# A change to a kernel

A Trainium2 kernel in Tile. Each change is traced through the code before it is run; then its result is given, and at the end why.

## The inputs

From the reference program:

~~~python
D_MODEL = 1024
BATCH = 1
SEQ = 1024
DEPTH = 1
GDN_HEADS = 8
GDN_HEAD_DIM = 128
GDN_WIDTH = GDN_HEADS * GDN_HEAD_DIM
CONV_K = 5
GLA_HEADS = 4
GLA_KEY_DIM = D_MODEL // 2
GLA_VAL_DIM = D_MODEL
GLA_HEAD_K = GLA_KEY_DIM // GLA_HEADS
GLA_HEAD_V = GLA_VAL_DIM // GLA_HEADS
GLA_GATE_RANK = 16
GLA_GATE_NORMALIZER = 16.0
CHUNK = 64
NORM_EPS = 1e-6
IN_SIZES = [
    3 * GDN_WIDTH,
    GDN_WIDTH,
    GDN_HEADS,
    GDN_HEADS,
    GDN_HEADS,
    GDN_HEADS,
    GLA_KEY_DIM,
    GLA_KEY_DIM,
    GLA_VAL_DIM,
    GLA_VAL_DIM,
    GLA_GATE_RANK,
    GLA_GATE_RANK,
    D_MODEL,
    D_MODEL,
]
N_IN = int(sum(IN_SIZES))
IN_SPLITS = [int(s) for s in np.cumsum(IN_SIZES)[:-1]]
kernel_name = "bidir_gdn_gla_gated_hybrid"
_drawn_inputs = setup_inputs
def setup_inputs(seed: int = 0) -> dict:
    key = jax.random.key(seed)
    ks = jax.random.split(key, 20)
    L, D = DEPTH, D_MODEL
    def nrm(k, shape, scale):
        return jax.random.normal(k, shape, jnp.float32) * scale
    def dt_bias(k):
        u = jax.random.uniform(k, (L, GDN_HEADS), jnp.float32)
        dt = jnp.exp(u * (math.log(0.1) - math.log(0.001)) + math.log(0.001))
        return dt + jnp.log(-jnp.expm1(-dt))
    def a_log(k):
        return jnp.log(jax.random.uniform(k, (L, GDN_HEADS), jnp.float32, 1.0, 16.0))
    return {
        "x": nrm(ks[0], (BATCH, SEQ, D), 1.0),
        "ln_pre_w": 1.0 + nrm(ks[1], (L, D), 0.02),
        "w_in": nrm(ks[2], (L, D, N_IN), D ** -0.5),
        "conv_w": nrm(ks[3], (L, CONV_K, 3 * GDN_WIDTH), CONV_K ** -0.5),
        "a_log_fwd": a_log(ks[4]),
        "a_log_bwd": a_log(ks[5]),
        "dt_bias_fwd": dt_bias(ks[6]),
        "dt_bias_bwd": dt_bias(ks[7]),
        "gdn_norm_w": 1.0 + nrm(ks[8], (L, GDN_HEAD_DIM), 0.02),
        "w_proj_gdn": nrm(ks[9], (L, GDN_WIDTH, D), GDN_WIDTH ** -0.5),
        "gk_w2_fwd": nrm(ks[10], (L, GLA_GATE_RANK, GLA_KEY_DIM), GLA_GATE_RANK ** -0.5),
        "gk_b2_fwd": nrm(ks[11], (L, GLA_KEY_DIM), 0.01),
        "gk_w2_bwd": nrm(ks[12], (L, GLA_GATE_RANK, GLA_KEY_DIM), GLA_GATE_RANK ** -0.5),
        "gk_b2_bwd": nrm(ks[13], (L, GLA_KEY_DIM), 0.01),
        "gla_norm_w": 1.0 + nrm(ks[14], (L, GLA_HEAD_V), 0.02),
        "w_proj_gla": nrm(ks[15], (L, GLA_VAL_DIM, D), GLA_VAL_DIM ** -0.5),
        "w_out": nrm(ks[16], (L, D, D), D ** -0.5),
        "ln_post_w": 1.0 + nrm(ks[17], (L, D), 0.02),
    }
def setup_inputs(seed=0):
    import zlib
    import numpy as np
    out = dict(_drawn_inputs(seed))
    spreads = {}
    factors = {'gdn_norm_w': 21.851,
     'gk_b2_fwd': 25.664,
     'gk_b2_bwd': 26.59,
     'gla_norm_w': 23.866,
     'ln_post_w': 12.016}
    for name, (base, spread) in spreads.items():
        noise = np.random.default_rng([zlib.crc32(name.encode()), seed]).standard_normal(out[name].shape)
        drawn = base * np.exp(spread * noise) if base else spread * noise
        out[name] = __import__('jax').numpy.asarray(drawn.astype(out[name].dtype))
    for name, factor in factors.items():
        out[name] = (out[name] * factor).astype(out[name].dtype)
    return out
~~~

## The kernel

This version passes the check below. Parts that the changes do not touch are left out, as marked.

~~~python
from contextlib import ExitStack, contextmanager
import concourse.bass as bass
import concourse.tile as tile
from concourse import mybir
from concourse._compat import with_exitstack
from concourse.act_sets import SETS
F32 = mybir.dt.float32
F32R = mybir.dt.float32r
AF = mybir.ActivationFunctionType
ALU = mybir.AluOpType
P = 128
T = 1024
D = 1024
NT = T // P
KD = D // P
KH = KD // 2
HA = 8
HB = 4
EPS = 1e-6
C_Z = 3072
C_AB = 4096
C_QB = 4128
C_KB = 4640
C_VB = 5152
C_GB = 6176
C_R = 7200
C_GA = 7232
C_GBT = 8256
WRAW, WSPLIT, XS, XP = 2, 4, 4, 3
A_ORDER = (1, 0, 2)
X_POOL = (1, 3, 5, 7)
LO_POOL = "azqv"
GA_AHEAD, GA_HEAD = 2, 2
GDN_FILL = [0, 0, 0, 0, 0, 0, 0, 13]
GLA_FILL = [1, 1, 1]
EXP_LN = [t.name for t in SETS].index("natural_log_exp_and_others")
SILU = [t.name for t in SETS].index("silu_and_others")
SQRT = [t.name for t in SETS].index("sqrt_and_others")
P_HEAD = 100000
P_Z = 115000
P_Y = 10000
P_DT = 12000
P_FILL = 10000000
CONSTS = {}
def const_array():
    import numpy as np
    k = np.arange(P)[:, None]
    i = np.arange(P)[None, :]
    f = lambda m: m.astype(np.float32)
    parts = {}
    parts["ident"] = f(k == i)
    parts["iu"] = f(k <= i)
    parts["il"] = f(k >= i)
    parts["su"] = f(k > i)
    parts["sl"] = f(k < i)
    cf = np.where(i >= 64, f((k >= 64) & (k <= i)), -f((k > i) & (k <= 63)))
    cb = np.where(i < 64, f((k >= i) & (k <= 63)), -f((k >= 64) & (k < i)))
    lo, hi = f(k <= 63), f(k >= 64)
    parts["cf"] = np.concatenate([cf, lo[:, :1], hi[:, :1]], 1) / 16.0
    parts["cb"] = np.concatenate([cb, hi[:, :1], lo[:, :1]], 1) / 16.0
    p = np.arange(P)
    half = (p % 32) // 16
    r = np.arange(32)[None, :, None]
    s = np.arange(16)[None, None, :]
    parts["yinit"] = f(r == 2 * s + half[:, None, None]).reshape(P, 512)
    off = 0
    for n, a in parts.items():
        CONSTS[n] = (off, a.shape[1])
        off += a.shape[1]
    return np.ascontiguousarray(np.concatenate(list(parts.values()), 1), dtype=np.float32)
@with_exitstack
def layer_kernel(
    ctx: ExitStack,
    tc: tile.TileContext,
    x, ln_pre_w, w_in, conv_w, a_log_fwd, a_log_bwd, dt_bias_fwd, dt_bias_bwd,
    gdn_norm_w, w_proj_gdn, gk_w2_fwd, gk_b2_fwd, gk_w2_bwd, gk_b2_bwd,
    gla_norm_w, w_proj_gla, w_out, ln_post_w, consts, out,
):
    nc = tc.nc
    x, out, w_in = x[0], out[0], w_in[0]
    w_proj_gdn, w_proj_gla, w_out = w_proj_gdn[0], w_proj_gla[0], w_out[0]
    conv_w = conv_w[0]
    PS = bass.MemoryType.PSUM
    const = ctx.enter_context(tc.tile_pool(name="const", bufs=1))
    small = ctx.enter_context(tc.tile_pool(name="small", bufs=2))
    wpool = ctx.enter_context(tc.tile_pool(name="wpool", bufs=2))
    gpool = ctx.enter_context(tc.tile_pool(name="gpool", bufs=2))
    hpool = ctx.enter_context(tc.tile_pool(name="hpool", bufs=1))
    dram = ctx.enter_context(tc.tile_pool(name="dram", bufs=1, space=bass.MemoryType.DRAM))
    pj = ctx.enter_context(tc.tile_pool(name="pj", bufs=2, space=PS))
    pg = ctx.enter_context(tc.tile_pool(name="pg", bufs=2, space=PS))
    psc = ctx.enter_context(tc.tile_pool(name="psc", bufs=1, space=PS))
    pacc = ctx.enter_context(tc.tile_pool(name="pacc", bufs=1, space=PS))
    @contextmanager
    def at(priority):
        before = tc.cur_priority
        tc.cur_priority = priority
        yield
        tc.cur_priority = before
    def bank(pool, tag, name):
        return pool.tile([P, 512], F32, tag=tag, name=name)
    def pool_mul(o, a, b):
        nc.vector.tensor_tensor(o, a, b, op=ALU.mult)
    def pool_add(o, a, b):
        nc.vector.tensor_tensor(o, a, b, op=ALU.add)
    def half(t):
        return slice(t * 512, t * 512 + 512)
    def by128(t):
        return t.rearrange("p (n i) -> p n i", i=P)
    def mm3(ps, lh, ll, rh, rl, n):
        steps = [(a, b, k) for k in range(n) for a, b in ((lh, rh), (lh, rl), (ll, rh))]
        for s, (a, b, k) in enumerate(steps):
            nc.tensor.matmul(ps, lhsT=a(k), rhs=b(k), start=(s == 0), stop=(s == len(steps) - 1))
    gdn_w = const.tile([P, 1], F32, name="gdn_w")
    gla_w = const.tile([P, 2], F32, name="gla_w")
    eps_t = {}
    for n, e in (("e6", EPS), ("eq", EPS * EPS * P), ("one", 1.0)):
        eps_t[n] = const.tile([P, 1], F32, name=f"eps_{n}")
        nc.gpsimd.memset(eps_t[n], e)
    hh = [hpool.tile([P, KD, 512], F32R, name=f"hh{i}") for i in range(2)]
    hl = [hpool.tile([P, KD, 512], F32R, name=f"hl{i}") for i in range(2)]
    oa_d, ob_d = (dram.tile([P, KD, T], F32, name=f"o{n}_d") for n in "ab")
    eg_d = dram.tile([2, HA, T], F32, name="eg_d")
    cr_d = dram.tile([HA, 2, T], F32, name="cr_d")
    z_d = dram.tile([P, HA, T], F32, name="z_d")
    r_d = dram.tile([32, T], F32, name="r_d")
    r3_d = dram.tile([2, 3, 17, T], F32, name="r3_d")
    w3_d = dram.tile([2, 3, 17, HB, 2, P], F32, name="w3_d")
    gt_d = [dram.tile([P, KD, T], F32, name=f"gt_d{i}") for i in range(2)]
    def split(src, hi, lo):
        nc.scalar.copy(hi, src)
        nc.vector.tensor_tensor(lo, src, hi.bitcast(F32), op=ALU.subtract)
    def load_w(src, cols, name, g):
        n = sum(w for _, w, _ in cols)
        kn = 512 // n
        raw = wpool.tile([P, kn, n], F32, tag="wraw", name=f"raw_{name}_{g}", bufs=WRAW)
        v = src.rearrange("(k p) n -> p k n", p=P)[:, g * kn:(g + 1) * kn]
        for c, w, to in cols:
            nc.sync.dma_start(raw[:, :, to:to + w], v[:, :, c:c + w])
        hi = wpool.tile([P, kn, n], F32R, tag="whi", name=f"hi_{name}_{g}", bufs=WSPLIT)
        lo = wpool.tile([P, kn, n], F32R, tag="wlo", name=f"lo_{name}_{g}", bufs=WSPLIT)
        i = nc.scalar.copy(hi, raw)
        if name == "sm":
            tc.keep_in_program_order(i)
        if name[0] in LO_POOL:
            nc.gpsimd.tensor_tensor(lo, raw, hi.bitcast(F32), op=ALU.subtract)
        else:
# ... lines 148 to 153 left out
    def plan_gates(place, n):
        gate_at[place] = [left.pop(0) for _ in range(min(n, len(left)))]
        plan.extend(gate_of(i) for i in gate_at[place])
# ... lines 157 to 175 left out
    def load_ahead():
        while len(loaded) < min(used[0] + WSPLIT, len(halves)):
            n_, src_, cols_, g_ = halves[len(loaded)]
            loaded.append(load_w(src_, cols_, n_, g_))
    def next_w(name, g):
        u = used[0]
        assert halves[u][0] == name and halves[u][3] == g, (halves[u], name)
        load_ahead()
        used[0] += 1
        return loaded[u]
# ... lines 186 to 200 left out
    def piece(ps, hi, lo, src, th, g, kn, cols=slice(0, 512)):
        for k in range(kn):
            kk = g * kn + k
            for a, b in ((hi, src[0]), (hi, src[1]), (lo, src[0])):
                nc.tensor.matmul(ps[:, cols], lhsT=a[:, k, :], rhs=b[th][:, kk, cols],
                                 start=kk == 0 and a is hi and b is src[0],
                                 stop=kk == KD - 1 and a is lo)
    def project(name, evac, src=None):
        ps = [bank(pj, "pj", f"pj_{name}_{th}") for th in range(2)]
        for g in range(2):
            hi, lo = next_w(name, g)
            for th in range(2):
                piece(ps[th], hi, lo, src or (hh, hl), th, g, KH)
        for th in range(2):
            evac(th, ps[th])
    def in_steps(name, ps, gn):
        w = [next_w(name, g) for g in range(gn)]
        def step(th, cols):
            for g in range(gn):
                piece(ps[th], *w[g], (hh, hl), th, g, KD // gn, cols)
        return [lambda th=th, c=c: step(th, slice(c, c + 256)) for th in range(2) for c in (0, 256)]
    def project_out(name, dst):
        def evac(th, ps):
            for c in range(2):
                g_ = gpool.tile([P, 256], F32, tag="gt", name=f"g{name}_{th}_{c}")
                nc.scalar.copy(g_, ps[:, 256 * c:256 * c + 256])
                nc.sync.dma_start(dst[:, half(th)][:, 256 * c:256 * c + 256], g_)
        project(name, evac)
    def gates(place):
        for i in gate_at[place]:
            project_out(f"t{i}", gt_d[i // KD][:, i % KD])
    mconst_cm = tc.tile_pool(name="mconst", bufs=1)
    mconst = mconst_cm.__enter__()
    o_y, _ = CONSTS["yinit"]
    o_c, _ = CONSTS["cf"]
    call = mconst.tile([P, CONSTS["su"][0]], F32, name="call")
    cw = mconst.tile([P, 24, 5], F32, name="cw")
    def cst(n):
        o, w = CONSTS[n]
        return call[:, o:o + w]
    ident = cst("ident")
    mask = (cst("iu"), cst("il"))
    oi, _ = CONSTS["iu"]
    mask2 = call[:, oi:oi + 256].rearrange("p (d i) -> p d i", d=2)
    def table(n):
        tc.keep_in_program_order(nc.scalar.add_instruction(mybir.InstLoadActFuncSet(
            name=nc.get_next_instruction_name(), engine=mybir.EngineType.Activation, ins=[], outs=[],
            act_func_set_id=n)))
    def exp_ln_table():
        table(EXP_LN)
    table(SQRT)
    with tc.tile_pool(name="xpool", bufs=2) as xpool:
        xt = [xpool.tile([P, D], F32, tag="xt", name=f"xt{t}", bufs=NT) for t in range(NT)]
        wpre = xpool.tile([P, D], F32, tag="wpre", name="wpre", bufs=1)
        cwn = xpool.tile([5, 3 * D], F32, name="cwn", tag="cwn", bufs=1)
        for t in range(4):
            nc.sync.dma_start(xt[t], x[t * P:(t + 1) * P, :])
            if t == 0:
                nc.sync.dma_start(wpre, ln_pre_w.broadcast_to([P, D]))
                nc.sync.dma_start(call, consts[:, :CONSTS["su"][0]])
        r_x = {}
        def stats(t):
            sq = xpool.tile([P, D], F32, tag="xq", name=f"sq{t}")
            ss, r = (xpool.tile([P, 1], F32, tag=n, name=f"{n}{t}", bufs=NT) for n in ("ssx", "rx"))
            i = nc.scalar.activation(sq, xt[t], AF.Square, accum_out=ss)
            if t < 4:
                tc.keep_in_program_order(i)
            tc.keep_in_program_order(nc.scalar.activation(r, ss, AF.Sqrt, bias=eps_t["e6"][:, 0:1], scale=1.0 / D))
            nc.vector.reciprocal(r, r)
            r_x[t] = r
        pts = {}
        def scaled(t):
            xs = xpool.tile([P, D], F32, tag="xs", name=f"xs{t}", bufs=XS)
            if t in X_POOL:
                nc.gpsimd.tensor_tensor(xs, xt[t], wpre, op=ALU.mult)
                nc.vector.tensor_scalar(xs, xs, r_x[t], None, op0=ALU.mult)
            else:
                nc.vector.scalar_tensor_tensor(xs, xt[t], r_x[t], wpre, op0=ALU.mult, op1=ALU.mult)
            pts[t] = [bank(*((psc, f"s{g}") if t % 2 else (pg, "g")), f"pt{t}_{g}") for g in range(2)]
            for g in range(2):
                for j in range(4):
                    k = 4 * g + j
                    nc.tensor.transpose(pts[t][g][:, j * P:(j + 1) * P], xs[:, k * P:(k + 1) * P], ident)
        def halves_of(t):
            for g in range(2):
                sl = (slice(None), slice(4 * g, 4 * g + 4), slice((t % 4) * P, (t % 4 + 1) * P))
                split(by128(pts[t][g]), hh[t // 4][sl], hl[t // 4][sl])
        for t in range(4):
            stats(t)
        load_ahead()
        for t in range(4):
            scaled(t)
            if t > 0:
                halves_of(t - 1)
        for t in range(4, NT):
            nc.sync.dma_start(xt[t], x[t * P:(t + 1) * P, :])
        nc.sync.dma_start(cwn, conv_w)
        nc.sync.dma_start(gdn_w, gdn_norm_w.rearrange("a p -> p a"))
        nc.sync.dma_start(gla_w, gla_norm_w.rearrange("a (e p) -> p (a e)", p=P))
        halves_of(3)
        for t in range(4, NT):
            stats(t)
            scaled(t)
            if t > 4:
                halves_of(t - 1)
        halves_of(NT - 1)
        ps_sm = [pacc.tile([64, 512], F32, tag=f"o{th}", name=f"pj_sm_{th}") for th in range(2)]
        ps_a = [bank(pj, "pj", f"pj_first_{th}") for th in range(2)]
        sm_steps = in_steps("sm", ps_sm, 1)
        a_steps = in_steps(f"a{A_ORDER[0]}_0", ps_a, 2)
        for i in range(4):
            sm_steps[i]()
            if i < 2:
                a_steps[i]()
        pcw = bank(pg, "g", "pcw")
        for t in range(24):
            nc.tensor.transpose(pcw[:, 5 * t:5 * t + 5], cwn[:, t * P:(t + 1) * P], ident[:5, :5])
        nc.vector.tensor_copy(cw, pcw[:, :120].rearrange("p (t k) -> p t k", k=5))
    SC = [P, 2, HA, NT]
    be = mconst.tile(SC, F32, name="be")
    nb = mconst.tile(SC, F32, name="nb")
    ev = mconst.tile([P, 2, 3, HA, NT], F32, name="ev")
    nE = mconst.tile(SC, F32, name="nE")
    def scan_gates(pool):
        ta_, tb_, tc_ = (pool.tile([P, 512], F32, tag="t2", name=f"scr{i}", bufs=4) for i in range(3))
        part = lambda t, o, n: t[:, o * P:(o + n) * P]
        v4 = lambda t: t.rearrange("p (d h n) -> p d h n", h=HA, n=NT)
        alog = tc_[:, 0:2 * HA].rearrange("p (d h) -> p d h", h=HA)
        dtb = tc_[:, 2 * HA:4 * HA].rearrange("p (d h) -> p d h", h=HA)
        for d, (al, dt) in enumerate(((a_log_fwd, dt_bias_fwd), (a_log_bwd, dt_bias_bwd))):
            nc.scalar.dma_start(alog[:, d, :], al.broadcast_to([P, HA]))
            nc.scalar.dma_start(dtb[:, d, :], dt.broadcast_to([P, HA]))
        smT = pool.tile([64, T], F32, tag="osq", name="smT", bufs=1)
        stl = pool.tile([P, 2, P], F32, tag="stl", name="stl", bufs=1)
        nc.scalar.dma_start(stl, consts[:, CONSTS["su"][0]:CONSTS["su"][0] + 2 * P].rearrange("p (d i) -> p d i", d=2))
        mid = pool.tile([P, 2, 130], F32, tag="t2", name="mid", bufs=4)
        nc.scalar.dma_start(mid, consts[:, o_c:o_c + 260].rearrange("p (d i) -> p d i", d=2))
        strict = [stl[:, d] for d in range(2)]
        ones = part(tb_, 3, 1)
        nc.gpsimd.memset(ones, 1.0)
        for th in range(2):
            nc.vector.tensor_copy(smT[:, half(th)], ps_sm[th])
        nc.sync.dma_start(r_d, smT[0:32])
        pab = bank(pg, "g", "pab")
        for n in range(NT):
            nc.tensor.transpose(pab[:, n * 32:(n + 1) * 32], smT[32:64, n * P:(n + 1) * P], ident[32:64, 32:64])
        ab = v4(part(ta_, 0, 2))
        nc.vector.tensor_copy(ab, pab[:, :256].rearrange("p (n q h) -> p q h n", q=4, h=HA))
        fl = lambda t: t.rearrange("p d h n -> p (d h n)")
        exp_ln_table()
        av = v4(part(tb_, 0, 1))
        nc.vector.tensor_tensor(av, ab[:, 0:2], dtb.unsqueeze(3).broadcast_to(SC), op=ALU.add)
        sp = v4(part(tb_, 1, 1))
        lb = v4(part(tc_, 1, 1))
        for o, v in ((sp, av), (lb, ab[:, 2:4])):
            nc.scalar.activation(o, v, AF.Abs)
            nc.scalar.activation(o, o, AF.Exp, scale=-1.0)
            nc.scalar.activation(o, o, AF.Ln, bias=eps_t["one"][:, 0:1])
        nc.vector.scalar_tensor_tensor(fl(sp), fl(av), 0.0, fl(sp), op0=ALU.max, op1=ALU.add)
        nc.vector.scalar_tensor_tensor(fl(lb), fl(ab[:, 2:4]), 0.0, fl(lb), op0=ALU.min, op1=ALU.subtract)
        nc.scalar.activation(be, lb, AF.Exp)
        nc.scalar.activation(alog, alog, AF.Exp)
        lg = v4(part(tb_, 2, 1))
        nc.vector.tensor_tensor(lg, sp, alog.unsqueeze(3).broadcast_to(SC), op=ALU.mult)
        nc.vector.tensor_scalar(lg, lg, -1.0, None, op0=ALU.mult)
        psg = bank(pg, "g", "psg")
        for d in range(2):
            rhs = lg[:, d].rearrange("p h n -> p (h n)")
            for q, m in enumerate((mask[d], strict[d], ones)):
                o = (d * 3 + q) * 64
                nc.tensor.matmul(psg[:, o:o + 64], lhsT=m, rhs=rhs, start=True, stop=True)
            o = 384 + d * 64
            nc.tensor.matmul(psg[:, o:o + 64], lhsT=mid[:, d, :P], rhs=rhs, start=True, stop=True)
        nc.scalar.activation(ev, psg[:, :384].rearrange("p (d q h n) -> p d q h n", d=2, q=3, h=HA), AF.Exp)
        nc.vector.tensor_scalar(nE, ev[:, :, 0], -1.0, None, op0=ALU.mult)
        cm = part(ta_, 0, 1)
        nc.vector.tensor_scalar(cm, psg[:, 384:512], 16.0, None, op0=ALU.mult)
        nc.vector.tensor_tensor(fl(nb), fl(lb), cm, op=ALU.subtract)
        peg = bank(pg, "g", "peg")
        for d in range(2):
            nc.tensor.transpose(peg[:64, d * P:(d + 1) * P], ev[:, d, 0].rearrange("p h n -> p (h n)"), ident)
            nc.tensor.transpose(peg[:64, (2 + d) * P:(3 + d) * P], cm[:, d * 64:d * 64 + 64], ident)
        eg = pool.tile([64, 4, P], F32, tag="t2", name="eg", bufs=4)
        nc.vector.tensor_copy(eg.rearrange("p d i -> p (d i)"), peg[:64])
        for d in range(2):
            nc.sync.dma_start(eg_d[d].rearrange("h (n i) -> (h n) i", i=P), eg[:, d])
            for h in range(HA):
                nc.sync.dma_start(cr_d[h, d].rearrange("(n i) -> n i", i=P), eg[h * NT:(h + 1) * NT, 2 + d])
    def finish(o_ps, wcol, rs, zs, o, dst, kc):
        pool_mul(zs, rs, zs)
        for sl, ps in o_ps:
            nc.vector.scalar_tensor_tensor(o[:, sl], ps, wcol, zs[:, sl], op0=ALU.mult, op1=ALU.mult)
        nc.sync.dma_start(dst[:, kc], o)
    def rs_of(sq, pair, lhsT, eps, name, banks):
        for i, b in enumerate(banks):
            pm = bank(*b, f"pm_{name}_{i}")
            if pair is None:
                nc.tensor.matmul(pm, lhsT=lhsT, rhs=sq[:, half(i)], start=True, stop=True)
            else:
                split(sq[:, half(i)], *pair)
                nc.tensor.matmul(pm, lhsT=lhsT, rhs=pair[0], start=True, stop=False)
                nc.tensor.matmul(pm, lhsT=lhsT, rhs=pair[1], start=False, stop=True)
            nc.scalar.activation(sq[:, half(i)], pm, AF.Ln, bias=eps_t[eps][:, 0:1])
        return nc.scalar.activation(sq, sq, AF.Exp, scale=-0.5)
    U = 2 * NT
    FW, BW = slice(0, NT), slice(NT, U)
    B32 = lambda b: slice(32 * b, 32 * b + 32)
    H64 = (slice(0, 64), slice(64, 128))
    def gdn_project(h, pool):
        a = [pool.tile([P, T], F32, tag=f"a{j}", name=f"{'qkv'[j]}{h}", bufs=2) for j in range(3)]
        silu = lambda t: tc.keep_in_program_order(nc.scalar.activation(t, t, AF.Silu))
        for j in A_ORDER:
            xp = pool.tile([P, T + 4], F32, tag="xp", name=f"xp{j}_{h}", bufs=XP)
            nc.gpsimd.memset(xp[:, 0:2], 0.0)
            nc.gpsimd.memset(xp[:, T + 2:T + 4], 0.0)
            evac = lambda th, ps: nc.scalar.copy(xp[:, 2 + th * 512:2 + th * 512 + 512], ps)
            if h == 0 and j == A_ORDER[0]:
                evac(0, ps_a[0])
                for i in range(2, 4):
                    a_steps[i]()
                evac(1, ps_a[1])
            else:
                project(f"a{j}_{h}", evac)
            ct = j * 8 + h
            if j == 0:
                nc.scalar.mul(a[j], xp[:, 0:T], cw[:, ct, 0:1])
            else:
                nc.vector.tensor_scalar(a[j], xp[:, 0:T], cw[:, ct, 0:1], None, op0=ALU.mult)
            for k in range(1, 5):
                nc.vector.scalar_tensor_tensor(a[j], xp[:, k:k + T], cw[:, ct, k:k + 1], a[j], op0=ALU.mult, op1=ALU.add)
            if h == 0 and j == A_ORDER[0]:
                table(SILU)
                silu(a[j])
                exp_ln_table()
        if h == 0:
            table(SILU)
            for j in A_ORDER[1:]:
                silu(a[j])
            exp_ln_table()
            with at(P_FILL):
                project_out("z0", z_d[:, 0])
            return a
        project_out(f"z{h}", z_d[:, h])
        zs[h - 1] = gdn_z(h - 1, pool)
        table(SILU)
        for t in a + [zs[h - 1]]:
            silu(t)
        exp_ln_table()
        return a
    zs = {}
    def gla_stacks(pool):
        t2 = lambda n, dt=F32: pool.tile([64, 512], dt, tag="t2", name=n, bufs=4)
        w2 = t2("w2")
        nc.gpsimd.memset(w2, 0.0)
        zero = t2("zero")
        nc.gpsimd.memset(zero, 0.0)
        for d, (w, b) in enumerate(((gk_w2_fwd, gk_b2_fwd), (gk_w2_bwd, gk_b2_bwd))):
            nc.sync.dma_start(w2[32 * d:32 * d + 16, :], w[0])
            nc.sync.dma_start(w2[32 * d + 16:32 * d + 17, :], b)
        wh, wl = t2("w2h", F32R), t2("w2l", F32R)
        split(w2, wh, wl)
        heads = lambda t: t.rearrange("r (h c) -> r h c", h=HB)
        for d in range(2):
            rows = slice(32 * d, 32 * d + 17)
            for i, w in enumerate((wh, wh, wl)):
                nc.sync.dma_start(w3_d[d, i, :, :, d], heads(w[rows].bitcast(F32)))
                nc.sync.dma_start(w3_d[d, i, :, :, 1 - d], heads(zero[0:17]))
        for th in range(2):
            r = t2(f"r{th}")
            nc.gpsimd.memset(r, 1.0)
            for d in range(2):
                nc.sync.dma_start(r[32 * d:32 * d + 16], r_d[16 * d:16 * d + 16, half(th)])
            rh, rl = t2(f"r{th}h", F32R), t2(f"r{th}l", F32R)
            split(r, rh, rl)
            for d in range(2):
                for i, a in enumerate((rh, rl, rh)):
                    nc.sync.dma_start(r3_d[d, i, :, half(th)], a[32 * d:32 * d + 17].bitcast(F32))
    def gdn_z(h, pool):
        z = pool.tile([P, T], F32, tag="zs", name=f"zs{h}", bufs=1)
        nc.sync.dma_start(z, z_d[:, h])
        return z
    def gdn_decay(h, pool):
        dt = pool.tile([P, U, P], F32, tag="dt", name=f"dt{h}", bufs=2)
        nc.sync.dma_start(dt.rearrange("p u i -> p (u i)"),
                          cr_d[h:h + 1].rearrange("h d t -> h (d t)").broadcast_to([P, 2 * T]))
        for d in range(2):
            s = 1 - 2 * d
            us = slice(d * NT, (d + 1) * NT)
            nc.gpsimd.affine_select(dt[:, us], dt[:, us], pattern=[[0, NT], [s, P]], compare_op=ALU.is_ge,
                                    fill=-1e30, base=0, channel_multiplier=-s)
        return dt
    def gdn_inverse(h, pool, sm, qkv, dt):
        qT, kT, vT = qkv
        t2 = lambda n, shape: pool.tile(shape, F32, tag="t2", name=f"{n}{h}", bufs=4)
        ktok = pool.tile([P, T], F32, tag="ktok", name=f"ktok{h}", bufs=2)
        vtok = vT
        n2 = sm.tile([P, NT], F32, tag="n2", name=f"n2_{h}")
        for g in range(2):
            pk = bank(pg, "g", f"pk{h}_{g}")
            for j in range(4):
                n = 4 * g + j
                nc.tensor.transpose(pk[:, j * P:(j + 1) * P], kT[:, n * P:(n + 1) * P], ident)
            nc.scalar.copy(ktok[:, half(g)], pk)
            for j in range(4):
                n = 4 * g + j
                sq = pk[:, j * P:(j + 1) * P]
                nc.scalar.activation(sq, sq, AF.Square, accum_out=n2[:, n:n + 1])
        rk2 = sm.tile([P, NT], F32, tag="rk2", name=f"rk2_{h}")
        nk = sm.tile([P, NT], F32, tag="nk", name=f"nk_{h}")
        nc.vector.tensor_scalar(n2, n2, EPS, None, op0=ALU.add)
        nc.vector.reciprocal(rk2, n2)
        c1 = sm.tile([P, 2, NT], F32, tag="c1", name=f"c1_{h}")
        c2 = sm.tile([P, 2, NT], F32, tag="c2", name=f"c2_{h}")
        tc.keep_in_program_order(nc.scalar.activation(nk, n2, AF.Ln))
        bias = sm.tile([P, 2, NT], F32, tag="bias", name=f"bias_{h}")
        nc.vector.tensor_tensor(bias, nb[:, :, h], nk.unsqueeze(1).broadcast_to([P, 2, NT]), op=ALU.subtract)
        nc.vector.tensor_tensor(c1, be[:, :, h], rk2.unsqueeze(1).broadcast_to([P, 2, NT]), op=ALU.mult)
        nc.vector.tensor_tensor(c2, c1, ev[:, :, 1, h], op=ALU.mult)
        for g in range(2):
            for d in range(2):
                for n in range(4 * g, 4 * g + 4):
                    u = d * NT + n
                    nc.scalar.activation(dt[:, u], dt[:, u], AF.Exp, bias=bias[:, d, n:n + 1])
        um = pool.tile([P, U, P], F32, tag="um", name=f"um{h}", bufs=2)
        for g in range(2):
            pk = bank(pg, "g", f"pgr{h}_{g}")
            for j in range(4):
                ns = slice((4 * g + j) * P, (4 * g + j + 1) * P)
                nc.tensor.matmul(pk[:, j * P:(j + 1) * P], lhsT=kT[:, ns], rhs=kT[:, ns], start=True, stop=True)
            for d in range(2):
                us = slice(d * NT + 4 * g, d * NT + 4 * g + 4)
                nc.vector.tensor_tensor(um[:, us], by128(pk), dt[:, us], op=ALU.mult)
        ul = t2("ul", [P, 32, U])
        uc = t2("uc", [P, NT, 32])
        for b in range(4):
            nc.scalar.copy(ul[B32(b), :, FW], um[B32(b), FW, B32(b)].rearrange("p u i -> p i u"))
            nc.vector.transpose(uc[B32(b)], um[B32(b), BW, B32(b)])
        nc.vector.tensor_copy(ul[:, :, BW], uc.rearrange("p u i -> p i u"))
        ul2 = pool.tile([P, 32, 32], F32, tag="ul2", name=f"ulb{h}", bufs=1)
        nc.vector.transpose(ul2, ul.unsqueeze(2).broadcast_to([P, 32, 2, U]))
        yl = t2("yl", [P, 32, 16])
        nc.gpsimd.dma_start(yl.rearrange("p r s -> p (r s)"), consts[:, o_y:o_y + 512])
        for i in range(31, 0, -1):
            for par in range(2):
# ... lines 545 to 548 left out
                tmp = sm.tile([P, 31 * 8], F32, tag=f"tmp{par}", name=f"tmp{h}_{i}_{par}", bufs=1)
# ... lines 550 to 553 left out
                nc.vector.tensor_tensor(yv[:, 0:i], yv[:, 0:i], tv, op=ALU.subtract)
        yt = t2("yt", [P, 16, 32])
        nc.vector.tensor_copy(yt, yl.rearrange("p r s -> p s r"))
        yt2 = t2("ytb", [P, 16, 2, 16])
        nc.vector.transpose(yt2.rearrange("p s h u -> p (s h u)"), yt.rearrange("p s r -> p (s r)"))
        yq = t2("yq", [P, U, 32])
        nc.vector.tensor_copy(yq.rearrange("p u (s h) -> p s h u", h=2), yt2)
        xq = t2("xq", [P, U, 32])
        nc.vector.transpose(xq.rearrange("p u i -> p (u i)"), yq.rearrange("p u i -> p (u i)"))
        ysrc = lambda d: yq if d == 0 else xq
        xsrc = lambda d: xq if d == 0 else yq
        us_of = (FW, BW)
        for d in range(2):
            for b in range(4):
                nc.scalar.copy(um[B32(b), us_of[d], B32(b)], ysrc(d)[B32(b), us_of[d], :])
        xa = t2("xa", [P, NT, 64])
        nc.gpsimd.memset(xa, 0.0)
        nc.vector.tensor_copy(xa[B32(0), :, 0:32], xq[B32(0), FW, :])
# ... lines 572 to 576 left out
        for d in range(2):
            for a, e in pairs[d]:
                for n in range(NT):
                    u = d * NT + n
                    nc.tensor.matmul(p1[B32(e), n * 32:n * 32 + 32], lhsT=um[B32(a), u, B32(e)],
                                     rhs=xsrc(d)[B32(a), u, :], start=True, stop=True)
        p1s = t2("p1s", [P, NT, 32])
        nc.vector.tensor_scalar(p1s.rearrange("p n i -> p (n i)"), p1[:, :256], -1.0, None, op0=ALU.mult)
        py = bank(pg, "g", f"py_{h}")
        for d in range(2):
            for a, e in pairs[d]:
                for n in range(NT):
                    u = d * NT + n
                    nc.tensor.matmul(py[B32(a), n * 32:n * 32 + 32], lhsT=p1s[B32(e), n, :],
                                     rhs=um[B32(e), u, B32(e)], start=True, stop=True)
        px = bank(pg, "g", f"px_{h}")
        for d, e in ((0, 1), (1, 2)):
            for n in range(NT):
                u = d * NT + n
                nc.tensor.matmul(px[B32(e), n * 32:n * 32 + 32], lhsT=um[B32(e), u, B32(e)],
                                 rhs=p1s[B32(e), n, :], start=True, stop=True)
        v32 = lambda ps: ps[:, :256].rearrange("p (n i) -> p n i", i=32)
        for d in range(2):
# ... lines 600 to 604 left out
        for d in range(2):
            a, e = H64[d], H64[1 - d]
            for n in range(NT):
                nc.tensor.matmul(p2[e, n * 64:n * 64 + 64], lhsT=um[a, d * NT + n, e], rhs=xa[a, n, :],
                                 start=True, stop=True)
        p2s = t2("p2s", [P, NT, 64])
        nc.scalar.mul(p2s.rearrange("p n i -> p (n i)"), p2, -1.0)
        p3 = bank(pg, "g", f"p3_{h}")
        for d in range(2):
            a, e = H64[d], H64[1 - d]
            for n in range(NT):
                nc.tensor.matmul(p3[a, n * 64:n * 64 + 64], lhsT=p2s[e, n, :], rhs=um[e, d * NT + n, e],
                                 start=True, stop=True)
        for d in range(2):
            a, e = H64[d], H64[1 - d]
# ... lines 620 to 628 left out
        for g in range(2):
            pk = bank(pg, "g", f"pkq{h}_{g}")
            for j in range(4):
                ns = slice((4 * g + j) * P, (4 * g + j + 1) * P)
                nc.tensor.matmul(pk[:, j * P:(j + 1) * P], lhsT=kT[:, ns], rhs=qT[:, ns], start=True, stop=True)
            for d in range(2):
                us = slice(d * NT + 4 * g, d * NT + 4 * g + 4)
                nc.vector.tensor_tensor(dt[:, us], by128(pk), dt[:, us], op=ALU.mult)
        return dt, um, ktok, vtok, c2
    def gdn_scan(h, pool, sm, qkv, dt, um, ktok, vtok, c2):
        qT, kT, _ = qkv
        qes = []
        for d in range(2):
            qe = pool.tile([P, T], F32, tag="qe", name=f"qe{d}_{h}", bufs=2)
# ... lines 643 to 645 left out
        osq = pool.tile([P, T], F32, tag="osq", name=f"osq{h}", bufs=1)
        nc.scalar.activation(osq, qT, AF.Square, scale=P * EPS ** 0.5)
        po = [bank(pacc, f"o{g}", f"po{h}_{g}") for g in range(2)]
        po_n = lambda n: po[n // 4][:, (n % 4) * P:(n % 4 + 1) * P]
        S = [None, None]
# ... lines 651 to 655 left out
        def add_o(n, lhsT, rhs):
            b = n // 4
            count[b] += 1
            nc.tensor.matmul(po_n(n), lhsT=lhsT, rhs=rhs, start=count[b] == 1, stop=count[b] == len(todo[b]))
        for s in range(NT):
# ... lines 661 to 663 left out
            for d, n in un:
# ... lines 665 to 667 left out
                else:
                    nc.tensor.matmul(pc[d][:, 0:P], lhsT=kT[:, ns], rhs=S[d], start=True, stop=True)
                    r[d] = sm.tile([P, P], F32, tag=f"r{d}", name=f"r{h}_{d}_{s}", bufs=1)
                    nc.vector.scalar_tensor_tensor(r[d], pc[d][:, 0:P], nE[:, d, h, n:n + 1], vtok[:, ns],
                                                   op0=ALU.mult, op1=ALU.add)
            for d, n in un:
                nc.tensor.matmul(pc[d][:, P:2 * P], lhsT=um[:, d * NT + n], rhs=r[d], start=True, stop=True)
                if s < NT - 1:
                    vd[d] = sm.tile([P, P], F32, tag=f"vd{d}", name=f"vd{h}_{d}_{s}", bufs=1)
                    nc.vector.tensor_scalar(vd[d], pc[d][:, P:2 * P], c2[:, d, n:n + 1], None, op0=ALU.mult)
                vn[d] = sm.tile([P, P], F32, tag=f"vn{d}", name=f"vn{h}_{d}_{s}", bufs=1)
                nc.scalar.copy(vn[d], pc[d][:, P:2 * P])
            S0 = list(S)
            if s < NT - 1:
                for d, n in un:
                    ns = slice(n * P, (n + 1) * P)
                    nc.tensor.matmul(pc[d][:, 2 * P:3 * P], lhsT=ktok[:, ns], rhs=vd[d], start=True, stop=True)
                    S[d] = sm.tile([P, P], F32, tag=f"S{d}", name=f"S{h}_{d}_{s}")
                    if s == 0:
# ... lines 687 to 700 left out
        o = pool.tile([P, T], F32, tag="qe", name=f"o{h}", bufs=2)
# ... lines 702 to 706 left out
    with tc.tile_pool(name="gdn", bufs=1) as pool, tc.tile_pool(name="gdns", bufs=2) as sm:
        scan_gates(pool)
        o128 = mconst.tile([P, P], F32, name="o128")
        nc.gpsimd.memset(o128, 1.0 / 128)
        with at(P_HEAD):
            dt = gdn_decay(0, pool)
        qkv = gdn_project(0, pool)
        for h in range(HA):
            with at(P_HEAD * (h + 1) + P_Y):
                inv = gdn_inverse(h, pool, sm, qkv, dt)
            if h < HA - 1:
                with at(P_HEAD * (h + 1) + P_DT):
                    dt = gdn_decay(h + 1, pool)
            cur = qkv
            with at(P_FILL + P_HEAD * (h + 1)):
                if h < HA - 1:
                    qkv = gdn_project(h + 1, pool)
            with at(P_FILL + P_HEAD * (h + 1)):
                gates(("gdn", h))
# ... lines 726 to 731 left out
    def gla_project(h, pool):
        qk = [pool.tile([P, T], F32, tag=f"qk{j}", name=f"qk{j}_b{h}", bufs=1) for j in range(2)]
        project(f"q{h}", lambda th, ps: nc.scalar.mul(qk[0][:, half(th)], ps, P ** -0.5))
        project(f"k{h}", lambda th, ps: nc.vector.tensor_copy(qk[1][:, half(th)], ps))
        return qk
    def gla_values(h, pool):
        vt = pool.tile([P, NT, 256], F32, tag="vt", name=f"vt{h}", bufs=1)
        for th in range(2):
            def evac(b, ps):
                n = 4 * th + 2 * b
                (nc.scalar.copy, nc.vector.tensor_copy)[b](vt[:, n:n + 2].rearrange("p n e -> p (n e)"), ps)
            project_tokens(f"v{h}_{th}", th, evac)
        return vt
    def gla_gates(h, pool):
        gs = pool.tile([P, 2, T], F32, tag="gs", name=f"gs{h}", bufs=1)
        for e in range(2):
            project(f"g{h}_{e}", lambda th, ps: nc.scalar.copy(gs[:, e, half(th)], ps))
        return gs
    def gla_t8(h, pool, n):
        return pool.tile([P, U, P], F32, tag="t8", name=f"{n}{h}", bufs=4)
    def gla_decay(h, pool, sm, r3, w3):
        gk = gla_t8(h, pool, "gk")
        for g in range(4):
            pz = bank(pg, "g", f"pz{h}_{g}")
            for j in range(2):
                n = 2 * g + j
                nc.tensor.matmul(pz[:, j * 256:(j + 1) * 256], lhsT=r3[:, n * P:(n + 1) * P],
                                 rhs=w3[:, h * 256:(h + 1) * 256], start=True, stop=True)
            e = sm.tile([P, 512], F32, tag="ge", name=f"ge{h}_{g}")
            nc.scalar.activation(e, pz, AF.Abs)
# ... lines 762 to 766 left out
    def gla_keys(h, pool, sm, gk, qk, cg):
        qT, kT = qk
        qq, kk = gla_t8(h, pool, "qq"), gla_t8(h, pool, "kk")
        ex = sm.tile([P, U, 2], F32, tag="ex", name=f"ex{h}")
        for d in range(2):
            for n0, cnt in ((0, 3), (3, 3), (6, 2)):
                pc = bank(pg, "g", f"pc{h}_{d}_{n0}")
                pcv = pc[:, :cnt * 130].rearrange("p (u i) -> p u i", i=130)
                for j in range(cnt):
                    u = d * NT + n0 + j
                    nc.tensor.matmul(pcv[:, j, :], lhsT=gk[:, 2 * (n0 + j) + d], rhs=cg[:, d], start=True, stop=True)
                us = slice(d * NT + n0, d * NT + n0 + cnt)
                cs = slice(n0 * P, (n0 + cnt) * P)
                e1 = sm.tile([P, 3 * P], F32, tag="e1", name=f"e1_{h}_{d}_{n0}")
                e2 = sm.tile([P, 3 * P], F32, tag="e2", name=f"e2_{h}_{d}_{n0}", bufs=1)
# ... lines 782 to 788 left out
        cd = sm.tile([P, U], F32, tag="cd", name=f"cd{h}")
# ... lines 790 to 799 left out
        am = pool.tile([P, NT, P], F32, tag="am", name=f"am_b{h}", bufs=1)
        for g in range(4):
            pa = bank(pg, "g", f"pa{h}_{g}")
            pav = pa.rearrange("p (n d i) -> p n d i", n=2, d=2)
            for j in range(2):
                for d in range(2):
                    u = d * NT + 2 * g + j
                    nc.tensor.matmul(pav[:, j, d], lhsT=kk[:, u], rhs=qq[:, u], start=True, stop=True)
            ta = sm.tile([P, 2, 2, P], F32, tag="ta", name=f"ta{h}_{g}")
            nc.vector.tensor_tensor(ta, pav, mask2.unsqueeze(1).broadcast_to([P, 2, 2, P]), op=ALU.mult)
            pool_add(am[:, 2 * g:2 * g + 2], ta[:, :, 0], ta[:, :, 1])
        return qq, kk, cd, ktok, am
    def gla_scan(h, pool, sm, o256, vt, gs, qq, kk, cd, ktok, am):
        sb = pool.tile([P, U, 256], F32, tag="sb", name=f"sb{h}", bufs=1)
        for s in range(NT - 1):
            for d in range(2):
# ... lines 816 to 818 left out
                p_s = bank(psc, f"s{d}", f"psb{h}_{u}")
                nc.tensor.matmul(p_s[:, :256], lhsT=ktok[:, u], rhs=vt[:, n], start=True, stop=True)
                nc.scalar.mul(sb[:, nx], p_s[:, :256], cd[:, u:u + 1])
                if s > 0:
# ... lines 823 to 829 left out
        for g in range(2):
# ... lines 831 to 843 left out
            ob_tile = lambda e, n, dt=F32: pool.tile([P, 512], dt, tag=f"ob{e}", name=f"ob{h}_{g}_{n}", bufs=1)
            sq = [pool.tile([P, 512], F32, tag=f"sq{e}", name=f"sq{e}_{h}_{g}", bufs=1) for e in range(2)]
# ... lines 846 to 853 left out
    late_cm = tc.tile_pool(name="late", bufs=2 * GA_AHEAD, side="right")
    late = late_cm.__enter__()
    gates_a = []
    def gate_a(m, where, tag="ga", bufs=2 * GA_AHEAD):
        ga = []
        for th in range(2):
            g_ = where.tile([P, 512], F32, tag=tag, name=f"ga{m}_{th}", bufs=bufs)
            nc.sync.dma_start(g_, gt_d[0][:, m, half(th)])
            i = nc.scalar.activation(g_, g_, AF.Sigmoid)
            tc.keep_in_program_order(i)
            ga.append(g_)
        return ga
    with tc.tile_pool(name="gla", bufs=1) as pool, tc.tile_pool(name="glas", bufs=2) as sm:
        r3 = pool.tile([102, T], F32R, name="r3")
        nc.scalar.dma_start(r3.bitcast(F32), r3_d.rearrange("d i r t -> (d i r) t"))
        w3 = pool.tile([102, HB * 256], F32R, name="w3")
        nc.scalar.dma_start(w3.bitcast(F32), w3_d.rearrange("d i r h e c -> (d i r) (h e c)"))
        o256 = pool.tile([P, P], F32R, name="o256")
        one = gpool.tile([P, 256], F32, name="one", tag="gt")
        nc.gpsimd.memset(one, 1.0 / 256)
        nc.gpsimd.tensor_copy(o256, one[:, :P])
        cg = pool.tile([P, 2, 130], F32, name="cg")
        nc.scalar.dma_start(cg, consts[:, o_c:o_c + 260].rearrange("p (d i) -> p d i", d=2))
        for h in range(HB):
            if h == 0:
# ... lines 879 to 894 left out
        def load_pair(dst, src, pool, tag):
            for k in range(KD):
                for th in range(2):
                    st = pool.tile([P, 512], F32, tag=tag, name=f"st_{k}_{th}", bufs=2)
                    nc.scalar.dma_start(st, src[:, k, half(th)])
                    split(st, dst[0][th][:, k, :], dst[1][th][:, k, :])
        load_pair((hh, hl), oa_d, sm, "ge")
    mconst_cm.__exit__(None, None, None)
    fp = ctx.enter_context(tc.tile_pool(name="fp", bufs=1))
# ... lines 904 to 907 left out
        def evac_a(th, ps):
            with at(0):
                nc.vector.tensor_tensor(ga[th], ga[th], ps, op=ALU.mult)
            nc.sync.dma_start(gt_d[0][:, m, half(th)], ga[th])
        project(f"y0_{m}", evac_a)
    late_cm.__exit__(None, None, None)
    big = lambda n, dt=F32R: fp.tile([P, KD, 512], dt, tag="ob", name=n, bufs=4)
# ... lines 915 to 918 left out
    def load_wo(c, hi, lo):
        for k in range(KD):
            raw = wpool.tile([P, 512], F32, tag="wraw", name=f"raw_o{c}_{k}", bufs=WRAW)
            nc.sync.dma_start(raw, wov[:, k, c * 512:(c + 1) * 512])
            split(raw, hi[:, k, :], lo[:, k, :])
        wo[c] = hi, lo
    for m in range(KD):
        def evac_b(th, ps):
            ya = fp.tile([P, 512], F32, tag="ya", name=f"ya{m}_{th}", bufs=2)
            nc.sync.dma_start(ya, gt_d[0][:, m, half(th)])
            gb = fp.tile([P, 512], F32, tag="gb", name=f"gb{m}_{th}", bufs=2)
            nc.sync.dma_start(gb, gt_d[1][:, m, half(th)])
            nc.scalar.activation(gb, gb, AF.Sigmoid)
            nc.vector.tensor_tensor(gb, gb, ps, op=ALU.mult)
            pool_add(gb, gb, ya)
            split(gb, hh[th][:, m, :], hl[th][:, m, :])
        project(f"y1_{m}", evac_b, ob)
        if m == 0:
            load_wo(0, *[fp.tile([P, KD, 512], F32R, name=f"wo0_{i}") for i in range(2)])
    load_wo(1, big("wo1_0"), big("wo1_1"))
    o0 = big("o0", F32)
    xr = fp.tile([P, 4, D], F32, tag="ob", name="xr", bufs=4)
    wpost = fp.tile([P, D], F32, name="wpost")
    nc.scalar.dma_start(wpost, ln_post_w.broadcast_to([P, D]))
    ss = const.tile([P, 2, NT], F32, name="ss_out")
    def out_piece(t, c, cols, pool, tag):
        th, tt = t // 4, slice((t % 4) * P, (t % 4 + 1) * P)
        ps = pool.tile([P, 512], F32, tag=tag, name=f"pout{t}_{c}_{cols.start}")[:, :cols.stop - cols.start]
        mm3(ps, lambda k: hh[th][:, k, tt], lambda k: hl[th][:, k, tt],
            lambda k: wo[c][0][:, k, cols], lambda k: wo[c][1][:, k, cols], KD)
        return ps
    def squares(ps, acc, name):
        junk = fp.tile([P, 512], F32, tag="gb", name=f"oj{name}", bufs=2)
        nc.scalar.activation(junk[:, :ps.shape[-1]], ps, AF.Square, accum_out=acc)
# ... lines 953 to 957 left out
    for t in range(NT):
        xv = xr[:, t % 4, :]
        nc.sync.dma_start(xv, x[t * P:(t + 1) * P, :])
        ot = fp.tile([P, 512], F32, tag="ya", bufs=2, name=f"ot{t}")
# ... lines 962 to 969 left out
        r = small.tile([P, 1], F32, tag="rx", name=f"ro{t}")
# ... lines 971 to 975 left out
_INS = ['x', 'ln_pre_w', 'w_in', 'conv_w', 'a_log_fwd', 'a_log_bwd', 'dt_bias_fwd', 'dt_bias_bwd',
        'gdn_norm_w', 'w_proj_gdn', 'gk_w2_fwd', 'gk_b2_fwd', 'gk_w2_bwd', 'gk_b2_bwd',
        'gla_norm_w', 'w_proj_gla', 'w_out', 'ln_post_w']
_OUTS = [((1, 1024, 1024), 'float32')]
def kernel(**inputs):
# ... lines 981 to 987 left out
    given = {n: _np.ascontiguousarray(inputs[n]) for n in _INS}
    given["consts"] = const_array()
    for name, a in given.items():
        arrays[f"in_{name}_dram"] = a
        args.append(nc.dram_tensor(f"in_{name}_dram", a.shape, _mybir.dt.from_np(a.dtype), kind="ExternalInput").ap())
    for i, (shape, dtype) in enumerate(_OUTS):
        dt = _mybir.dt.from_np(_np.dtype(dtype))
        args.append(nc.dram_tensor(f"out_{i}_dram", shape, dt, kind="ExternalOutput").ap())
# ... lines 996 to 1000 left out
~~~

## The check

Each version is built for the chip and then run in the instruction-level simulator with its race detector on. The run must end, and the outputs must be finite and agree with the reference within bounds. A version can fail by a data race, a semaphore race, a deadlock, NaN or inf, wrong values, a read of memory that it has not written, or a refusal by the build. The simulator fills memory that was never written with NaN and refuses most reads of bytes that still belong to an earlier tile. Tile gives a tile its slot at its first write; tiles of one tag take their slots in the order in which the code first writes them, while other ready work may be reordered; a deadlock over slots is found when the kernel is built.

## Change 1, to the kernel above

~~~diff
--- before.py
+++ after.py
@@ -26,7 +26,8 @@
 C_R = 7200
 C_GA = 7232
 C_GBT = 8256
-WRAW, WSPLIT, XS, XP = 2, 4, 4, 3
+WRAW, WSPLIT, XS, XP = 2, 4, 4, 2
+A_BUFS = (2, 3, 3)
 A_ORDER = (1, 0, 2)
 X_POOL = (1, 3, 5, 7)
 LO_POOL = "azqv"
@@ -331,11 +332,10 @@
             nc.scalar.dma_start(alog[:, d, :], al.broadcast_to([P, HA]))
             nc.scalar.dma_start(dtb[:, d, :], dt.broadcast_to([P, HA]))
         smT = pool.tile([64, T], F32, tag="osq", name="smT", bufs=1)
-        stl = pool.tile([P, 2, P], F32, tag="stl", name="stl", bufs=1)
-        nc.scalar.dma_start(stl, consts[:, CONSTS["su"][0]:CONSTS["su"][0] + 2 * P].rearrange("p (d i) -> p d i", d=2))
-        mid = pool.tile([P, 2, 130], F32, tag="t2", name="mid", bufs=4)
-        nc.scalar.dma_start(mid, consts[:, o_c:o_c + 260].rearrange("p (d i) -> p d i", d=2))
-        strict = [stl[:, d] for d in range(2)]
+        msk = pool.tile([P, 4, P], F32, tag="t2", name="msk", bufs=4)
+        nc.scalar.dma_start(msk[:, 0:2], consts[:, CONSTS["su"][0]:CONSTS["su"][0] + 2 * P].rearrange("p (d i) -> p d i", d=2))
+        nc.scalar.dma_start(msk[:, 2:4], consts[:, o_c:o_c + 260].rearrange("p (d i) -> p d i", d=2)[:, :, :P])
+        strict, mid = ([msk[:, 2 * q + d] for d in range(2)] for q in range(2))
         ones = part(tb_, 3, 1)
         nc.gpsimd.memset(ones, 1.0)
         for th in range(2):
@@ -370,7 +370,7 @@
                 o = (d * 3 + q) * 64
                 nc.tensor.matmul(psg[:, o:o + 64], lhsT=m, rhs=rhs, start=True, stop=True)
             o = 384 + d * 64
-            nc.tensor.matmul(psg[:, o:o + 64], lhsT=mid[:, d, :P], rhs=rhs, start=True, stop=True)
+            nc.tensor.matmul(psg[:, o:o + 64], lhsT=mid[d], rhs=rhs, start=True, stop=True)
         nc.scalar.activation(ev, psg[:, :384].rearrange("p (d q h n) -> p d q h n", d=2, q=3, h=HA), AF.Exp)
         nc.vector.tensor_scalar(nE, ev[:, :, 0], -1.0, None, op0=ALU.mult)
         cm = part(ta_, 0, 1)
@@ -407,7 +407,7 @@
     B32 = lambda b: slice(32 * b, 32 * b + 32)
     H64 = (slice(0, 64), slice(64, 128))
     def gdn_project(h, pool):
-        a = [pool.tile([P, T], F32, tag=f"a{j}", name=f"{'qkv'[j]}{h}", bufs=2) for j in range(3)]
+        a = [pool.tile([P, T], F32, tag=f"a{j}", name=f"{'qkv'[j]}{h}", bufs=A_BUFS[j]) for j in range(3)]
         silu = lambda t: tc.keep_in_program_order(nc.scalar.activation(t, t, AF.Silu))
         for j in A_ORDER:
             xp = pool.tile([P, T + 4], F32, tag="xp", name=f"xp{j}_{h}", bufs=XP)
~~~

### Trace

1. The hunks in diff order:
 - Constants: `XP` goes from 3 to 2, and `A_BUFS = (2, 3, 3)` is new.
 - `scan_gates`: `stl` (own tag, 1 slot) and `mid` (tag "t2", [P,2,130]) are replaced by one `msk` [P,4,P] in tag "t2". It is filled by two scalar-queue DMAs. `strict` and `mid` become lists of views.
 - The `mid` matmul takes `lhsT=mid[d]` and writes psg columns 384..511.
 - `gdn_project`: tags a0, a1 and a2 get 2, 3 and 3 slots; tag xp gets 2.
 - PSUM pools are untouched.

2. Is the new unpacking correct Python? `strict, mid = ([msk[:, 2 * q + d] for d in range(2)] for q in range(2))` yields two lists. q=0 gives blocks 0 and 1 as `strict`; q=1 gives blocks 2 and 3 as `mid`. Each view is [128,128]. The first list is consumed with q=0 before q advances, and its elements are evaluated at once, so no late binding remains. `scan_gates` is printed in full. The uses are `strict[d]` in the `enumerate` tuple and `mid[d]` in the last matmul. The old name `stl` has no reader left.

3. Do the blocks hold the same numbers? Offsets from `const_array`: ident 0, iu 128, il 256, su 384, sl 512, cf 640 (width 130), cb 770 (width 130), yinit 900. The first DMA reads columns 384..639 into blocks 0 and 1: su, then sl, exactly the former `stl`. The second reads 640..899, splits it as (2,130) and keeps the first 128 of each: 640..767 and 770..897. The destination `msk[:, 2:4]` is [128,2,128], and the source after `[:, :, :P]` is also [128,2,128]. The old operand was `mid[:, d, :P]`, the same elements. The two dropped columns per direction were not read here; `gla_keys` uses `cg`, loaded separately with all 260 columns.

4. Is every byte of `msk` written before its read? Blocks 0..1 and 2..3 together cover 512 columns. They are disjoint, so completion order between the two DMAs does not matter. The matmuls read through views of one tile, and Tile adds the waits on both transfers. Both sides are fp32 and the last dimension is contiguous. The DMA side steps partitions only in dim 0, as the Trainium skill's DMA page requires. Operands are F32 SBUF on 128 partitions, legal for TensorE.

5. Slots of tag "t2" (4 of 2048 B; `msk` is 4*128*4 = 2048 B, so the slot size does not grow). First writes in code order are: tc_ (alog DMA), msk, tb_ (`memset(ones)`), ta_ (`tensor_copy(ab, ...)`). That fills four slots. The fifth tile is `eg`, written after the psg matmuls. By then tc_ has had its last read in `tensor_tensor(fl(nb), fl(lb), cm)` and msk in the `mid[d]` matmul. Neither read needs `eg`. Could `strict`, now living in a rotating slot, be overwritten early? Its release depends on all its accessors, the strict matmuls included. `eg` or a later t2 tile must wait for that.

6. xp with two slots. Head 0, order (1,0,2): xp1 takes slot 0 and xp0 slot 1. xp2's `memset(xp[:, 0:2])` waits for the five conv operations on xp1. Those need xp1's evacuations (`evac(0, ps_a[0])`, `a_steps[2..3]`, `evac(1, ps_a[1])`), cw, and a free a1 slot: all earlier in program order. A middle trip, head 4: xp1 waits for the conv reads of head 3's xp0, and so on. Head 7 is the same. The pads at 0..1 and T+2..T+3 are memset for every tile, so a reused slot never exposes old pad bytes.

7. Can the xp wait close a cycle through the a tags or the ordered scalar chain? Conv of head h+1 needs an a0 slot. Two slots hold heads h and h-1, so it waits for head h-1's readers, as before. a1 and a2 now have three slots: head h+1 waits only for head h-2, a looser condition. The silus kept in program order for h+1 need conv h+1, and nothing there needs a tile first written later. The nk Ln of `gdn_inverse(h)` comes before `gdn_project(h+1)` in the code. Each of these slot waits thus points backwards in the program. While xp is full, a pj bank may be held longer by an unevacuated projection. The conv that frees xp runs on vector or scalar and needs no pj bank, so this costs time only.

8. Are the three-slot a tiles used consistently? Printed code creates a0..a2 only in `gdn_project`. `vtok = vT` and qT, kT stay alive through the scan, and their accessors are tracked. Parts of `gdn_inverse` and `gdn_scan` are left out; whether they name these tags is not visible.

9. Space, which is tight, in bytes per partition during the gdn phase. wpool: (2+4+4)*2048 = 20480. gpool 2048. hpool 65536. mconst: 1536+480+512+512+1536+512+512 = 5600. const and small about 288. gdns: n2, rk2, nk 192; c1, c2, bias 384; tmp 1984; r, vd, vn 3072; S 2048; total 7680. The gdn pool before: t2 8192, osq 4096, stl 1024, a 24576, xp 12336, zs 4096, dt 16384, ktok 8192, um 16384, ul2 4096, qe 8192 = 107568. Sum before: 209200.

10. The change adds 2*4096 = 8192 for a1 and a2, removes 4112 (one xp) and 1024 (stl): net +3056, giving 212256. Rounding each 4112 B xp up to 32 B adds 32, so 212288. The SBUF page gives about 208 KiB usable, which leaves about 500 B. Does an unseen tile take that? Keeping `stl` would give 213312, over the limit, so folding it away is exactly what the count calls for. Hidden tiles in the left-out scan lines remain the one open point. `late` and the gla pools open after the gdn pool closes, and xpool closes before it opens.

11. Weighing. Values, coverage and shapes of `msk` are identical to the old operands; the slot waits traced above all point backwards; the printed space fits by roughly 0.5 KiB. The riskiest new access is the strict matmul reading `msk` from the rotating t2 tag, closed by `eg` being first written after those matmuls and by the tile's tracked release. The leftover risk is a build refusal for space from an unseen tile. The forecast is that the version passes.

Verdict before the run: it passes the check (chance of passing: 86 in 100).

### Result

The version passed the check. It also gave the right result on a Trainium2 chip.

## Why change 1 passed

A near version deadlocked:

~~~text
DeadlockException: Deadlock detected!
Tile scr0_540 (needed by I-565, InstTensorCopy from kernel.py::349) is waiting for a slot of tag 't2' of pool 'gdn' (bufs=4); all of that tag's slots are held by mid_550, scr1_541, scr2_542, stl_548.
Tile zs1_2630 (needed by I-2631, InstDMACopy from kernel.py::481) is waiting for a slot of tag 'zs' of pool 'gdn' (bufs=1); all of that tag's slots are held by zs0_1652.
Tile osq1_2644 (needed by I-2645, InstActivation from kernel.py::648) is waiting for a slot of tag 'osq' of pool 'gdn' (bufs=1); all of that tag's slots are held by osq0_1666.
[cut]
~~~

From that version to this one:

~~~diff
--- before.py
+++ after.py
@@ -333,9 +333,8 @@
             nc.scalar.dma_start(dtb[:, d, :], dt.broadcast_to([P, HA]))
         smT = pool.tile([64, T], F32, tag="osq", name="smT", bufs=1)
-        stl = pool.tile([P, 2, P], F32, tag="t2", name="stl", bufs=4)
-        nc.scalar.dma_start(stl, consts[:, CONSTS["su"][0]:CONSTS["su"][0] + 2 * P].rearrange("p (d i) -> p d i", d=2))
-        mid = pool.tile([P, 2, 130], F32, tag="t2", name="mid", bufs=4)
-        nc.scalar.dma_start(mid, consts[:, o_c:o_c + 260].rearrange("p (d i) -> p d i", d=2))
-        strict = [stl[:, d] for d in range(2)]
+        msk = pool.tile([P, 4, P], F32, tag="t2", name="msk", bufs=4)
+        nc.scalar.dma_start(msk[:, 0:2], consts[:, CONSTS["su"][0]:CONSTS["su"][0] + 2 * P].rearrange("p (d i) -> p d i", d=2))
+        nc.scalar.dma_start(msk[:, 2:4], consts[:, o_c:o_c + 260].rearrange("p (d i) -> p d i", d=2)[:, :, :P])
+        strict, mid = ([msk[:, 2 * q + d] for d in range(2)] for q in range(2))
         ones = part(tb_, 3, 1)
         nc.gpsimd.memset(ones, 1.0)
@@ -372,5 +371,5 @@
                 nc.tensor.matmul(psg[:, o:o + 64], lhsT=m, rhs=rhs, start=True, stop=True)
             o = 384 + d * 64
-            nc.tensor.matmul(psg[:, o:o + 64], lhsT=mid[:, d, :P], rhs=rhs, start=True, stop=True)
+            nc.tensor.matmul(psg[:, o:o + 64], lhsT=mid[d], rhs=rhs, start=True, stop=True)
         nc.scalar.activation(ev, psg[:, :384].rearrange("p (d q h n) -> p d q h n", d=2, q=3, h=HA), AF.Exp)
         nc.vector.tensor_scalar(nE, ev[:, :, 0], -1.0, None, op0=ALU.mult)
~~~

The tight place is tag `t2` with four slots inside `scan_gates`. Before anything in that tag can be released, first writes arrive for `tc_` (the `alog` DMA), `msk`, `tb_` (`nc.gpsimd.memset(ones, 1.0)`) and `ta_` (`nc.vector.tensor_copy(ab, ...)`): four tiles, four slots. The line that keeps it so is `msk = pool.tile([P, 4, P], F32, tag="t2", name="msk", bufs=4)`, which puts all four masks into one 2048 B tile.

The near version drew `stl` and `mid` separately from `t2`. Its message says `scr0` waits while the slots are held by `mid`, `scr1`, `scr2` and `stl`. `scr0` is `ta_`. The masks are last read by the psg matmuls, whose rhs `lg` comes from `ab`, which lies in `ta_`; `scr1` (`ones`, `lg`) and `scr2` (`alog`, `lb`) are also read after `ab`. So no holder can be released first. The later `zs1` and `osq1` waits are likely consequences.

In the kernel before the change, `tag="stl"` with its own slot protected this: only `mid` and the three scratch tiles were first written in `t2` before the psg matmuls. The deciding rule is that a tile's release depends on all its accessors; the message shows the four holders still in their slots.

The trace in hindsight. The forecast was right. Step 5 decided it: it listed `tc_`, `msk`, `tb_`, `ta_` as four first writes for four slots and found `eg` first written only after the psg matmuls. The near version's message confirms that a fourth tile of the tag first written before `ta_` leaves `ta_`, the fifth, without a slot.

The recounted sum holds: 209200 + 3056 + 32 = 212288, which leaves about 500 B of the about 208 KiB.

Step 11 named the `msk` and `eg` reuse as riskiest; the closer edge was `ta_` taking the last free slot, which step 5 had counted.

Steps 8 to 10 rested partly on left-out lines of `gdn_inverse` and `gdn_scan`. The pass settles that their tiles fit and that two `xp` slots close no cycle. The chip run supports the values.

To carry over. When a tile is moved from its own tag into a shared tag, count every tile of that tag first written before the earliest holder's last read, and check that the last of them can get a slot without needing its own result.
